# A change to a kernel

A Trainium2 kernel in raw Bass. Each change is traced through the code before it is run; then its result is given, and at the end why.

## The inputs

From the reference program:

~~~python
D_MODEL = 1024
BATCH = 1
SEQ = 512
DEPTH = 2
CHUNK = 64
Q_BLOCK = 128
N_MIXERS = 2
DIFF_HEADS = 8
DIFF_HEAD_DIM = D_MODEL // (2 * DIFF_HEADS)
SB_HEADS = 16
SB_HEAD_DIM = D_MODEL // SB_HEADS
N_GROUPS = 4
EXPERTS_PER_GROUP = 8
N_EXPERTS = N_GROUPS * EXPERTS_PER_GROUP
TOP_K = 2
EXPERT_HIDDEN = D_MODEL // 2
MOE_BLOCK = 128
RMS_EPS = 1e-6
SUBLN_EPS = 1e-5
MEM_LEN = 256
EPS = 1e-6
GLA_HEADS = 4
GLA_DV = 96
GLA_DK = 48
GLA_QK = GLA_HEADS * GLA_DK
GLA_WIDTH = GLA_HEADS * GLA_DV
GLA_GATE_RANK = 16
GLA_TAU = 16.0
GLA_CHUNK = 64
CONV_WIDTH = 256
CONV_K = 3
MLA_HEADS = 6
MLA_NOPE = 64
MLA_ROPE = 32
MLA_V = 64
MLA_Q_RANK = 256
MLA_KV_RANK = 256
MLA_WIDTH = MLA_HEADS * MLA_V
ROPE_BASE = 10000.0
D_MIX = GLA_WIDTH + CONV_WIDTH + MLA_WIDTH
MEM_HEADS = 4
MEM_HEAD_DIM = 128
MEM_INNER = MEM_HEADS * MEM_HEAD_DIM
IN_WIDTH = sum(IN_SPLITS)
_drawn_inputs = setup_inputs
def setup_inputs(seed=0):
    out = dict(first_inputs(seed))
    for name, value in second_inputs(seed + 1).items():
        if name != "x":
            out[name + "_2"] = value
    return out
def setup_inputs(seed=0):
    import zlib
    import numpy as np
    out = dict(_drawn_inputs(seed))
    spreads = {}
    factors = {'norm1_g': 3.373,
     'diff_lambda_k1': 8.0,
     'diff_lambda_q2': 8.0,
     'diff_subln_g': 3.934,
     'router_group_b': 5.185,
     'router_expert_b': 3.932,
     'gla_b_gate_2': 8.0,
     'gla_norm_2': 5.772,
     'mla_q_norm_2': 8.0,
     'mla_kv_norm_2': 8.0,
     'norm_xattn_2': 8.0,
     'norm_mem_2': 8.0,
     'norm_final_2': 2.826}
    for name, (base, spread) in spreads.items():
        noise = np.random.default_rng([zlib.crc32(name.encode()), seed]).standard_normal(out[name].shape)
        drawn = base * np.exp(spread * noise) if base else spread * noise
        out[name] = __import__('jax').numpy.asarray(drawn.astype(out[name].dtype))
    for name, factor in factors.items():
        out[name] = (out[name] * factor).astype(out[name].dtype)
    return out
~~~

## The kernel

This version passes the check below. Parts that the changes do not touch are left out, as marked.

~~~python
import math
from contextlib import ExitStack
import numpy as np
import concourse.bass as bass
from concourse import mybir
F32 = mybir.dt.float32
F32R = mybir.dt.float32r
I32 = mybir.dt.int32
ALU = mybir.AluOpType
ACT = mybir.ActivationFunctionType
AX = mybir.AxisListType.X
P = 128
D = 1024
S = 512
T = S // P
KD = D // P
DEPTH = 2
BANK = 512
BANKS = 8
SLOTS = 4
SLOT = 4096
NEG = -1e30
BIG = float(1 << 20)
DIFF_HEADS = 8
DIFF_LAMBDA_INIT = 0.8 - 0.6 * math.exp(0.0)
SB_HEADS = 16
HD = 64
GROUPS = 4
PER_GROUP = 8
EXPERTS = GROUPS * PER_GROUP
HIDDEN = 512
KH = HIDDEN // P
ROWS = 64
MORE_BLOCKS = 2 * S // ROWS
MAX_BLOCKS = EXPERTS + MORE_BLOCKS
MIN_PAIRS = EXPERTS // 2
MAX_PAIRS = MAX_BLOCKS // 2
TABLE = MAX_BLOCKS + 4
MEM = 256
MT = MEM // P
GH, GDK, GDV, CHUNK = 4, 48, 96, 64
GQK, GV = GH * GDK, GH * GDV
CW = 256
MH, NOPE, ROPE, MV = 6, 64, 32, 64
MQ = NOPE + ROPE
RANK = 256
XH, XD = 4, 128
IN_SPLITS = (GQK, GQK, GV, 16, GV, CW, CW, CW, CW, RANK, RANK, ROPE, MH * MV)
IN_WIDTH = sum(IN_SPLITS)
IN_AT = [sum(IN_SPLITS[:n]) for n in range(len(IN_SPLITS))]
(C_GQ, C_GK, C_GV, C_GLR, C_GGATE, C_CC, C_CB, C_CH, C_CGATE, C_CQ, C_CKV, C_KR, C_MGATE) = IN_AT
WHOLE = IN_WIDTH // BANK
TAIL = IN_WIDTH % BANK
IN_CHUNKS = [(BANK * n, BANK) for n in [4, 5] + list(range(4))]
AFTER_LATENTS, AFTER_TAIL, AFTER_NORM = 1, 2, 3
UNITS = {("qkv", 0): 3 * D // BANK, ("qkv", 1): 3 * D // BANK, ("attn_out", 0): D // BANK,
# ... lines 57 to 93 left out
    def __init__(self, kind, arg, fill, load, turn, residual, scaled, grouped, tiles_before, updates):
        self.kind, self.arg, self.fill, self.load, self.turn, self.residual = kind, arg, fill, load, turn, residual
        self.scaled, self.grouped, self.tiles_before = scaled, grouped, tiles_before
        self.updates = updates
# ... lines 98 to 110 left out
def diff_order():
    order = []
    for what, s in attention_steps(DIFF_HEADS, AHEAD, ()):
        if what == "turned" and s % MOD_EVERY in (MOD_FROM, MOD_FROM + 1) and s // MOD_EVERY < MOD_GROUPS - 1:
            order += [("mod" if s % MOD_EVERY == MOD_FROM else "mod_rest", s // MOD_EVERY + 1)]
        order += [("map0", s), ("map1", s)] if what == "scores" else [(what, s)]
    return order
def diff_fills():
    numbered = [what_s for what_s in diff_order() if what_s[0] != "mod_rest"]
    return {what_s: n for n, what_s in enumerate(numbered)}
# ... lines 121 to 137 left out
def gla_fill(stage, what, h, part=0):
    first = stage.fill + 16
    if what == "update":
        return first + 4 * h + part - (h > 0)
    if what == "scores":
        return first + 4 * h + 2 - (h > 0)
    return first + 4 * h + 6 - 3 * (h == GH - 1)
ROUNDER = 1.5 * 2.0 ** 23
_T0 = 6.28125
_T1 = float(np.float32(np.floor((2 * math.pi - _T0) * 2 ** 20) / 2 ** 20))
TURN = (_T0, _T1, 2 * math.pi - _T0 - _T1)
PI_BELOW = 3.1415925
AHEAD = 2
UNSCALED = ("mix", "xattn")
MOD_CHUNKS = 4
MOD_GROUPS = DEPTH * 6 * D // (MOD_CHUNKS * BANK)
MOD_EVERY = 6
MOD_FROM = 4
N_FIRST = 4
N_MIXER = 7
N_LATE = 2 + 4 + 9
# ... lines 159 to 212 left out
def build_program(nc, x, c, norm1_g, norm2_g, ada_w, ada_b, diff_w_in, diff_w_out,
# ... lines 214 to 220 left out
    TABLE_WIDTH = tables.shape[1]
    plan, last_reader = plan_stages()
    ctx = ExitStack()
    with ctx:
        def sbuf(name, shape, dtype=F32):
            return ctx.enter_context(nc.sbuf_tensor(name, shape, dtype))
        def semaphore(name):
            return ctx.enter_context(nc.semaphore(name))
        def twofold(name, shape):
            with nc.sbuf_tensor(name + "_rounded", [P, math.prod(shape[1:])], F32R) as rounded:
                pass
            return sbuf(name, shape), rounded
        XN, XN_R = twofold("normed_by_token", [P, T, D])
        HT, HT_R = twofold("normed_by_feature", [P, KD, S])
        BIGA, BIGA_R = twofold("projections", [P, T * 3136])
        RING, RING_R = twofold("weight_ring", [P, SLOTS, SLOT])
        X = sbuf("residual", [P, T, D])
        GB = sbuf("gates", [P, 2, D])
        SCR, SCR_R = twofold("scratch", [P, 6144])
        CON = sbuf("constants", [P, TABLE_WIDTH])
        COLS = sbuf("columns", [P, 4, KD])
        GCOL = sbuf("gain_columns", [P, 10, KD])
        PS = ctx.enter_context(nc.psum_tensor("banks", [P, BANKS, BANK], F32))
        QT = BIGA[:, 0:4096].rearrange("p (c s) -> p c s", c=8)
        KT = BIGA[:, 4096:8192].rearrange("p (c s) -> p c s", c=8)
        V = BIGA[:, 8192:12288].rearrange("p (t n) -> p t n", t=T)
        PR = BIGA[:, 0:T * IN_WIDTH].rearrange("p (t n) -> p t n", t=T)
        def const(name):
            a, n = table_at[name]
            return CON[:, a:a + n]
        ident = const("ident")
        ones = const("ones")
        SUMSQ = sbuf("sum_of_squares", [P, 32])
        RSTD = sbuf("reciprocal_rms", [P, 32])
        QUERY_SCALE = RSTD[:, 16:16 + T]
        MX = sbuf("row_max", [P, 4, 2])
        SUM = sbuf("row_sum", [P, 4, 2])
        RCP = sbuf("row_reciprocal", [P, 4, 2])
        LAMV = sbuf("lambda_vectors", [P, 4, HD])
        LAM = sbuf("lambda", [P, 8])
        SUBG = sbuf("subln_gain", [P, 2])
        MODC = sbuf("modulation_columns", [P, 4, KD])
        CCOL = sbuf("condition", [P, 4, KD])
        RW = sbuf("router_weights", [P, KD, GROUPS + EXPERTS])
        RB = sbuf("router_bias", [P, GROUPS + EXPERTS])
        WTS = sbuf("expert_weights", [P, 2, T])
        TABI = sbuf("slot_table", [P, 2, TABLE], I32)
        CTRL = sbuf("block_experts", [1, MAX_BLOCKS + 8], I32)
        ROWS_IN = sbuf("block_rows_in", [P, 1], I32)
        TICK = sbuf("carrier", [P, 1], I32)
        ROWS_OUT = sbuf("block_rows_out", [P, 1], I32)
        ROPES = sbuf("rope_tables", [P, 5, T, ROPE // 2])
        COS, SIN, ANGLE = ROPES[:, 0], ROPES[:, 1], ROPES[:, 2:5]
        CB = ROPES.rearrange("p a t n -> p (a t n)")[:, 0:KD * 32].rearrange("p (k n) -> p k n", k=KD)
        POSI = sbuf("positions", [P, T], I32)
        POSF = sbuf("positions_float", [P, T])
        SIN_T = [ANGLE[:, n] for n in range(3)]
        GW = LAMV[0:32].rearrange("p a n -> p (a n)")[:, 0:GQK]
        GN = RW[:, :, :].rearrange("p k n -> p (k n)")[:, 0:GDV]
        at = table_at["alibi"][0]
        CWT = CON[:, at:at + 3 * CW].rearrange("p (j n) -> p j n", j=3)
        RG = sbuf("rank_gains", [P, 2, 2])
        xn_d = nc.dram_tensor("xn_rows", [S, D], F32, kind="Internal").ap()
        mod_d = nc.dram_tensor("modulation", [DEPTH, 6 * D], F32, kind="Internal").ap()
        y_d = nc.dram_tensor("y_rows", [2 * S, D], F32, kind="Internal").ap()
        memory_d = nc.dram_tensor("memory_keys_values", [DEPTH, P, XH * MEM + MT * XH * XD], F32, kind="Internal").ap()
        bank_full = [semaphore(f"bank_full{n}") for n in range(BANKS)]
        bank_drained = [semaphore(f"bank_drained{n}") for n in range(BANKS)]
        slot_loaded = [semaphore(f"slot_loaded{n}") for n in range(SLOTS)]
        inputs_in = semaphore("inputs_in")
        dve_done = semaphore("dve_done")
        act_done = semaphore("act_done")
        pool_done = semaphore("pool_done")
        def full_wait(eng, n):
            eng.wait_ge(bank_full[n % BANKS], n // BANKS + 1)
        def drained_wait(eng, n):
            eng.wait_ge(bank_drained[n % BANKS], n // BANKS + 1)
        def free_wait(eng, n):
            if n >= BANKS:
                eng.wait_ge(bank_drained[n % BANKS], n // BANKS)
        def loaded_wait(eng, u):
            eng.wait_ge(slot_loaded[u % SLOTS], 16 * (u // SLOTS + 1))
        def bank(n):
            return PS[:, n % BANKS, :]
        def slot(u, width, k=KD):
            return RING[:, u % SLOTS, 0:k * width].rearrange("p (k n) -> p k n", k=k)
        def residual_wait(eng, stage, t=None):
            if stage.residual is None:
                return
            how, n = stage.residual
            tiles = range(T) if t is None else [t]
            if how == "updates":
                eng.wait_ge(residual_written, n - T + 1 + tiles[-1])
            else:
                for tile in tiles:
                    drained_wait(eng, n + 2 * tile)
                    drained_wait(eng, n + 2 * tile + 1)
        residual_written = semaphore("residual_written")
        act_prepared = semaphore("act_prepared")
        dve_prepared = semaphore("dve_prepared")
        sumsq_ready = semaphore("sumsq_ready")
        rstd_ready = semaphore("rstd_ready")
        xn_ready = semaphore("xn_ready")
        chunk_high = semaphore("chunk_high")
        chunk_low = semaphore("chunk_low")
        unit_low = semaphore("unit_low")
        mod_stored = [semaphore(f"mod_stored{n}") for n in range(2)]
        mod_columns_in = semaphore("mod_columns_in")
        mod_gates_in = semaphore("mod_gates_in")
        first_ada_in = [semaphore(f"first_ada_in{n}") for n in range(MOD_CHUNKS)]
        bias_row_in = semaphore("bias_row_in")
        mod_read = semaphore("mod_read")
        squares_ready = semaphore("squares_ready")
        group_sums = semaphore("group_sums")
        group_rstd = semaphore("group_rstd")
        group_normed = semaphore("group_normed")
        negmax_ready = semaphore("negmax_ready")
        diff_exp = semaphore("diff_exp")
        diff_ready = semaphore("diff_ready")
        z_full = semaphore("z_full")
        fail_ready = semaphore("fail_ready")
        chance_ready = semaphore("chance_ready")
        a_ready = semaphore("a_ready")
        fail_padded = semaphore("fail_padded")
        a_turned = semaphore("a_turned")
        a_copied = semaphore("a_copied")
        o_full = semaphore("o_full")
        o_drained = semaphore("o_drained")
        router_in = semaphore("router_in")
        group_shift = semaphore("group_shift")
        even_logits_out = semaphore("even_logits_out")
        group_exp = semaphore("group_exp")
        pair_diff = semaphore("pair_diff")
        pair_exp = semaphore("pair_exp")
        assigned = semaphore("assigned")
        one_hots = semaphore("one_hots")
        blocks_ready = semaphore("blocks_ready")
        xn_stored = semaphore("xn_stored")
        experts_over = semaphore("experts_over")
        expert_banks_over = semaphore("expert_banks_over")
        memory_in = semaphore("memory_in")
        memory_stored = semaphore("memory_stored")
        rows_back = [semaphore(f"rows_back{t}") for t in range(T)]
        weighted = semaphore("weighted")
        gain_in = semaphore("gain_in")
        mixer_in = semaphore("mixer_in")
        tail_split = semaphore("tail_split")
        mixer_up = semaphore("mixer_up")
        soft_in = semaphore("soft_in")
        soft_log = semaphore("soft_log")
        soft_ready = semaphore("soft_ready")
        decays_ready = semaphore("decays_ready")
        decayed = semaphore("decayed")
        pool_cleared = semaphore("pool_cleared")
        state_ready = semaphore("state_ready")
        gate_exp = semaphore("gate_exp")
        gate_reciprocal = semaphore("gate_reciprocal")
        conv_in = semaphore("conv_in")
        mixed = semaphore("mixed")
        angles = semaphore("angles")
        rope_ready = semaphore("rope_ready")
        late_inputs_in = semaphore("late_inputs_in")
        stored = semaphore("stored")
        PARTS = 6
        class Blocks:
            def __init__(self, layer):
                def s(name):
                    return semaphore(f"{name}_{layer}")
# ... lines 389 to 406 left out
        XG = SCR[:, 0:512]
        XGT = SCR[:, 512:1024].rearrange("p (j h s) -> p j h s", j=4, h=2)
        HID = SCR[:, 1024:1280]
        HIDT = SCR[:, 1280:1536].rearrange("p (j h s) -> p j h s", j=2, h=2)
        YB = SCR[:, 1536:2048]
        GE = SCR[:, 2048:2304]
        GR = SCR[:, 2304:2560]
        Y2 = [XN, HT.rearrange("p (t a) n -> p t (a n)", t=T)]
        PART = SLOT // 2
        PART_AT = [RING[:, n // 2, PART * (n % 2):PART * (n % 2 + 1)] for n in range(2 * SLOTS)]
# ... lines 417 to 419 left out
        MOD_ROW = [SCR[:, 4096 + BANK * n:4096 + BANK * (n + 1)] for n in range(2)]
        MOD_BIAS = GB[0:1].rearrange("p a n -> p (a n)")
        MOD_WIDTH = MOD_CHUNKS * BANK
        FIRST_ADA = [buf[:, n:n + SLOT].rearrange("p (k n) -> p k n", k=2) for buf, n in ((BIGA, 0), (BIGA, SLOT), (BIGA, 2 * SLOT), (SCR, 0))]
        MEM_W = [BIGA[:, SLOT * n:SLOT * (n + 1)].rearrange("p (k n) -> p k n", k=KD) for n in range(2)]
        MEMT = BIGA[:, 8192:10240].rearrange("p (t n) -> p t n", t=MT)
        MEM_OUT = BIGA[:, 8192:10240]
        MEM_K = MEM_OUT[:, 0:XH * MEM].rearrange("p (h s) -> p h s", h=XH)
        MEM_V = MEM_OUT[:, XH * MEM:].rearrange("p (t n) -> p t n", t=MT)
        MEMHT = BIGA[:, 10240:12288].rearrange("p (k s) -> p k s", k=KD)
        MEM_AT = 24
        QM = SCR[:, 0:2304].rearrange("p (t h n) -> p t h n", t=T, h=MH)
        KM = SCR[:, 2304:4608].rearrange("p (t h n) -> p t h n", t=T, h=MH)
        VM = SCR[:, 4608:6144].rearrange("p (t h n) -> p t h n", t=T, h=MH)
        XQT = BIGA[:, 0:2048].rearrange("p (h s) -> p h s", h=XH)
        XKT = BIGA[:, 2048:3072].rearrange("p (h s) -> p h s", h=XH)
        XV = BIGA[:, 3072:4096].rearrange("p (t n) -> p t n", t=MT)
        XKV = BIGA[:, 2048:4096]
        def SA(s):
            return SCR[:, 1024 * (s % 3):1024 * (s % 3 + 1)].rearrange("p (m n) -> p m n", m=2)
        def AT(s):
            return SCR[:, 3072 + BANK * (s % 2):3072 + BANK * (s % 2 + 1)]
        def SP1(stage, s):
            return GB.rearrange("p a n -> p (a n)")[:, BANK * (s % 3):BANK * (s % 3 + 1)]
        def AT1(stage, s):
            return HT[:, s % 2, :] if stage.kind == "latent" else SCR[:, BANK * (s % 2):BANK * (s % 2 + 1)]
        def LQT(h):
            return HT[:, 4 + h % 2, :]
        def LKT(h):
            return HT[:, 6 + h % 2, :]
        TAIL_RAW, TAIL_LOW, TAIL_HIGH = (buf[:, 4096 + KD * TAIL * n:4096 + KD * TAIL * (n + 1)].rearrange("p (k n) -> p k n", k=KD)
                                         for buf, n in ((SCR, 0), (SCR_R, 0), (SCR_R, 1)))
        TAIL_BY_FEATURE = SCR[0:TAIL, 4096 + 2 * KD * TAIL:4096 + 2 * KD * TAIL + S]
        LTT = XN[:, 0:2, :].rearrange("p a (b n) -> p (a b) n", b=2)
        LATENT_SQUARES = XN[:, 2:4, :].rearrange("p a (b n) -> p (a b) n", b=4)
        LATENT_AT = 8
        SOFT = SCR[:, 0:768].rearrange("p (t n) -> p t n", t=T)
        QD = SCR[:, 768:1536].rearrange("p (t n) -> p t n", t=T)
        KI = SCR[:, 1536:2304].rearrange("p (t n) -> p t n", t=T)
        KE = SCR[:, 2304:3072].rearrange("p (t n) -> p t n", t=T)
        GLA_SQUARES = SCR[:, 1536:1536 + T * GV]
        GLT = SCR[:, 3072:3584]
        DEC = SCR[:, 3584:3616]
        GQT = HT[:, 0:4, :]
        GKT = HT[:, 4:8, :]
# ... lines 465 to 467 left out
        def GAT(h):
            return SCR[:, 3616 + BANK * (h % 2):3616 + BANK * (h % 2 + 1)].rearrange("p (t n) -> p t n", t=T)
        def GST(h):
            return GB.rearrange("p a n -> p (a n)")[:, 768 * (h % 2):768 * (h % 2 + 1)].rearrange("p (j n) -> p j n", j=8)
        GATES = ((C_GGATE, GV), (C_CGATE, CW), (C_MGATE, MH * MV))
        PIECES = len(GATES) * T * 2
        def gate_piece(n):
            j, t, half = n // (2 * T), n // 2 % T, n % 2
            at, width = GATES[j]
            width //= 2
            first = (GV if j == 1 else 0) + half * width
            return j, t, slice(half * width, (half + 1) * width), PR[:, t, at + half * width:at + (half + 1) * width], XN[:, t, first:first + width]
        def normed_after(stage):
            return T if stage.kind == "otrans" else T * (2 + stage.turn)
        def squares_before(stage):
            return T + 2 * stage.turn + (stage.kind == "gla")
        def soft_base(stage):
            return DIFF_HEADS * T + stage.turn * (MH + XH) * T + (MH * T if stage.kind == "xattn" else 0)
        ROUTE = {}
        at = 0
        for name, dims in (("logits", (T, 36)), ("gmax", (T,)), ("gshift", (T, 4)), ("gexp", (T, 4)), ("gsum", (T,)),
# ... lines 489 to 492 left out
                           ("assign1", (T, 32)), ("assign2", (T, 32)), ("assigned", (T, 32)), ("rank", (T, 32)),
# ... lines 494 to 507 left out
        def RT(name):
            return ROUTE[name]
        OUTS = GROUPS + EXPERTS
        HALF_ROWS = [slice(HD * m, HD * m + OUTS) for m in range(2)]
        def gains(stage):
            which, layer = stage.arg
            if which == "first1":
                return X, T, COLS[:, 1, :], COLS[:, 0, :]
            if which == "first2":
                return X, T, COLS[:, 3, :], COLS[:, 2, :]
            return X, T, GCOL[:, {"mix": 4, "xattn": 6}[which] + layer, :], None
        def lane_columns(stage, k):
            if stage.arg[0] == "first2":
                h, j = divmod(k, KD // 2)
                return slice(BANK * h + j, BANK * (h + 1), KD // 2)
            return slice(k, D, KD)
        def mod_group(g):
            return g // 3, slice(g % 3 * MOD_CHUNKS * BANK, (g % 3 + 1) * MOD_CHUNKS * BANK)
        def ada_rows(g, i):
            layer, cols = mod_group(g)
            return by_row(ada_w[layer], cols.start, cols.stop)[:, 2 * i:2 * i + 2, :]
        def group_stored(eng, g):
            eng.wait_ge(mod_stored[g % 2], 16 * (g // 2 + 1))
        STICK_STEPS = SB_HEADS // 2 * T
        STICK_AHEAD = 3
        LAST_DIAGONAL = const("alibi")
        STICK_PAD = S + 1
        xn_flat = XN.rearrange("p t n -> p (t n)")
        FAIL = [xn_flat[:, 2 * STICK_PAD * n:2 * STICK_PAD * (n + 1)].rearrange("p (m n) -> p m n", m=2) for n in range(3)]
        CHANCE = [SCR[:, 1024 * n:1024 * (n + 1)].rearrange("p (m n) -> p m n", m=2) for n in range(4)]
        A_TURNED = [SCR[:, 4096 + 1024 * n:4096 + 1024 * (n + 1)] for n in range(2)]
        def stick_scores(s):
            return PS[:, 2 * (s % 2):2 * (s % 2) + 2, 0:P * (s % T + 1)]
        STICK_TURNED = PS[:, 4:6, :].rearrange("p b n -> p (b n)")
        def soft_plan(stage):
            if stage.kind == "latent":
                order = attention_steps(MH, AHEAD, ("turn_q", "turn_k"))
                return order, MH, float(MQ) ** -0.5, lambda i: P * (i + 1), MV, GV + CW
            order = attention_steps(XH, AHEAD, ())
            return order, XH, float(XD) ** -0.5, lambda i: MEM, XD, 0
        def scale_of(stage, r, scale):
            return scale if stage.kind == "latent" else QUERY_SCALE[:, r % T:r % T + 1]
        def by_row(w, n0, n1):
            return w[:, n0:n1].rearrange("(p k) n -> p k n", p=P)
        def by_chunk(w, n0, n1):
            return w[:, n0:n1].rearrange("(k p) n -> p k n", p=P)
        def weight_loads(stage):
            loads = whole_loads(stage)
            return [load for unit in loads for load in (unit, None)] if stage.units else loads
# ... lines 557 to 578 left out
        HT_HIGH = SCR_R[:, 0:KD * S].rearrange("p (k s) -> p k s", k=KD)
        HT_LOW = HT_R.rearrange("p (k s) -> p k s", k=KD)
        def unit_width(stage, i):
            return BANK
        def rounded_slot(u, width):
            return RING_R[:, (u % SLOTS) * SLOT:(u % SLOTS) * SLOT + KD * width].rearrange("p (k n) -> p k n", k=KD)
        def product_after(stage, steps=1):
            after = [p for p in plan[plan.index(stage):] if p.kind != "memory"][steps]
            return after if after.units else None
        def stage_of(kind, layer):
            return next(stage for stage in plan if (stage.kind, stage.arg) == (kind, layer))
# ... lines 590 to 592 left out
            def bias_row(g):
                layer, cols = mod_group(g)
                sp.dma_start(MOD_BIAS, ada_b[layer:layer + 1, cols]).then_inc(bias_row_in, 16)
# ... lines 596 to 601 left out
            def load_early(stage, units):
                for i in units:
                    width, k, src = whole_loads(stage)[i]
                    u = stage.load + 2 * i
                    full_wait(sp, last_reader[u - SLOTS])
                    sp.dma_start(slot(u, width, k), src).then_inc(slot_loaded[u % SLOTS], 16)
                    loaded_early.add(u)
            for stage in plan:
                layer = stage.arg
                def modulation_columns(layer, quarters):
                    for q, part in quarters:
                        columns, row = MODC[:, q, :], mod_d[layer, part * D:(part + 1) * D]
                        if q < 2:
                            sp.dma_start(columns, row.rearrange("(p k) -> p k", p=P)).then_inc(mod_columns_in, 16)
                        else:
                            sp.dma_start(columns.rearrange("p (h k) -> p h k", h=2), row.rearrange("(h p k) -> p h k", h=2, p=P)).then_inc(mod_columns_in, 16)
                def modulation_gates(layer):
                    for which, part in enumerate((2, 5)):
                        sp.dma_start(GB[:, which, :], mod_d[layer, part * D:(part + 1) * D].partition_broadcast(P)).then_inc(mod_gates_in, 16)
# ... lines 621 to 706 left out
                    def expert_parts(e):
                        e = e if isinstance(e, int) else bass.ds(e, 1)
                        if isinstance(e, int):
                            e = slice(e, e + 1)
                        gate, up = (w[layer, e].rearrange("a (h p k) n -> h p (a k) n", h=2, p=P) for w in (expert_w_gate, expert_w_up))
                        down = expert_w_down[layer, e].rearrange("a (h p k) n -> h p (a k) n", h=2, p=P)
                        return gate[0], gate[1], up[0], up[1], down[0], down[1]
                    def part_at(slot_of, k):
                        return PART_AT[slot_of].rearrange("p (k n) -> p k n", k=k)
# ... lines 716 to 739 left out
        def _(pe):
            def fill_done(last, n):
                last.then_inc(bank_full[n % BANKS], 1)
            pe.wait_ge(inputs_in, 16 * N_FIRST)
            for stage in plan:
# ... lines 745 to 747 left out
                def mod_bias(n, g):
                    pe.wait_ge(bias_row_in, 16 * (g + 1))
                    for m in range(MOD_CHUNKS):
                        pe.matmul(bank(n)[32 * m:32 * (m + 1), :], ones[0:1, 0:32], MOD_BIAS[:, m * BANK:(m + 1) * BANK], start=True, stop=False, skip_group_check=True)
                def mod_unit(n, i, w):
                    for k in range(2):
                        for m in range(MOD_CHUNKS):
                            last = pe.matmul(bank(n)[32 * m:32 * (m + 1), :], CB[:, 2 * i + k, :], w[:, k, m * BANK:(m + 1) * BANK],
                                             start=False, stop=i == MOD_CHUNKS - 1 and k == 1, skip_group_check=True)
                    return last
                def logit_products(route, m):
                    n = route.fill
                    if m == 0:
                        free_wait(pe, n)
                        pe.wait_ge(router_in, 96 * (route.arg + 1))
                    for k in (2 * m, 2 * m + 1):
                        drained_wait(pe, n - KD + k)
                    for k in (2 * m, 2 * m + 1):
                        last = pe.matmul(bank(n)[HALF_ROWS[k % 2], :], RW[:, k, :], HT[:, k, :], start=m == 0, stop=m == KD // 2 - 1, skip_group_check=True)
                    return last
# ... lines 768 to 789 left out
                def unit_ready(i):
                    loaded_wait(pe, u0 + 2 * i + 1)
                    pe.wait_ge(unit_low, stage.units_before + i + 1)
                    return rounded_slot(u0 + 2 * i + 1, unit_width(stage, i)), rounded_slot(u0 + 2 * i, unit_width(stage, i))
                def chunk_ready(k):
                    pe.wait_ge(chunk_high, stage.splits_before + k + 1)
                    pe.wait_ge(chunk_low, stage.splits_before + k + 1)
                def split_fill(n, out_ap, left, right):
                    free_wait(pe, n)
                    for k in range(KD):
                        if n == f0:
                            chunk_ready(k)
                        (left_high, left_low), (right_high, right_low) = left(k), right(k)
                        pe.matmul(out_ap, left_high, right_high, start=k == 0, stop=False)
                        pe.matmul(out_ap, left_low, right_high, start=False, stop=False)
                        last = pe.matmul(out_ap, left_high, right_low, start=False, stop=k == KD - 1)
                    fill_done(last, n)
# ... lines 807 to 879 left out
                if stage.kind == "stick":
                    for n in range(f0 - BANKS, f0):
                        drained_wait(pe, n)
                    for r in range(STICK_STEPS + STICK_AHEAD + 1):
# ... lines 884 to 901 left out
                        if s >= 0:
# ... lines 903 to 906 left out
                            for kt in range(i + 1):
                                for m in range(2):
                                    last = pe.matmul(PS[HD * m:HD * (m + 1), 6 + c % 2, i * P:(i + 1) * P], V[:, kt, (2 * c + m) * HD:(2 * c + m + 1) * HD],
                                                     A_TURNED[s % 2][:, (2 * kt + m) * P:(2 * kt + m + 1) * P], start=kt == 0, stop=kt == i, skip_group_check=True)
                            last.then_inc(o_full, 1)
                if stage.kind in ("otrans", "mtrans", "xtrans"):
# ... lines 913 to 952 left out
                if stage.kind == "route":
# ... lines 954 to 958 left out
                    for t in range(T):
                        last = pe.matmul(bank(f0 + 1)[:, t * OUTS:(t + 1) * OUTS], RT("by_feature")[rows, t * P:(t + 1) * P], const("both_halves")[rows, :], start=True, stop=True)
                    fill_done(last, f0 + 1)
                    free_wait(pe, f0 + 2)
                    pe.wait_ge(assigned, layer + 1)
                    a = RT("assigned")
                    for t in range(T):
                        for j in range(t + 1):
                            pe.matmul(bank(f0 + 2)[:, t * EXPERTS:(t + 1) * EXPERTS], const("before") if j == t else ones, a[:, j, :], start=j == 0, stop=j == t)
                    for t in range(T):
                        last = pe.matmul(bank(f0 + 2)[:, T * EXPERTS:(T + 1) * EXPERTS], ones, a[:, t, :], start=t == 0, stop=t == T - 1)
# ... lines 970 to 985 left out
                if stage.kind == "experts":
                    s = blocks[layer]
                    def rows_by_feature():
                        for j in range(4):
                            last = pe.transpose(PS[:, 0, j * P:(j + 1) * P], XG[:, j::4], ident)
                        last.then_inc(s.rows_turned, 1)
# ... lines 992 to 997 left out
                    with pe.Fori(0, n_pairs) as b:
                        for i in range(2):
                            pe.wait_ge(s.rows_ready, 2 * b + (i + 1))
                            for n in range(4):
# ... lines 1002 to 1004 left out
                                for j in range(4):
                                    for half in range(2):
                                        last = pe.matmul(PS[ROWS * half:ROWS * (half + 1), 1 + n // 2, 0:HIDDEN // 2], XGT[:, j, h, :],
                                                         w[:, j, HIDDEN // 2 * half:HIDDEN // 2 * (half + 1)],
                                                         start=h == 0 and j == 0, stop=h == 1 and j == 3, skip_group_check=True)
                                last.then_inc(s.used, 1)
                            pe.wait_ge(s.gathered, 32 * b + (16 * i + 32))
# ... lines 1012 to 1018 left out
                            for h in range(2):
                                w = PART_AT[PARTS * i + 4 + h].rearrange("p (k n) -> p k n", k=2)
                                pe.wait_ge(s.loaded[PARTS * i + 4 + h], 16 * b + 16)
                                for j in range(2):
                                    for half in range(2):
                                        last = pe.matmul(PS[ROWS * half:ROWS * (half + 1), 4, :], HIDT[:, j, h, :], w[:, j, BANK * half:BANK * (half + 1)],
                                                         start=h == 0 and j == 0, stop=h == 1 and j == 1, skip_group_check=True)
                                last.then_inc(s.used, 1)
                    pe.wait_ge(expert_banks_over, 2 * (layer + 1))
# ... lines 1028 to 1070 left out
                if stage.kind in ("latent", "xattn"):
# ... lines 1072 to 1080 left out
                    for (what, s), n in made.items():
# ... lines 1082 to 1087 left out
                        if what == "scores":
                            L = span(i)
# ... lines 1090 to 1188 left out
        def _(act):
            own = [0]
            def settle(instruction):
                own[0] += 1
                instruction.then_inc(act_done, 1)
                act.wait_ge(act_done, own[0])
            def drained(instruction, n):
                instruction.then_inc(bank_drained[n % BANKS], 1)
            def unit_high(stage, i):
                if i == stage.units:
                    return
                u, width = stage.load + 2 * i, unit_width(stage, i)
                loaded_wait(act, u)
                if u + 1 >= SLOTS:
                    full_wait(act, last_reader[u + 1 - SLOTS])
                act.copy(rounded_slot(u + 1, width), slot(u, width)).then_inc(slot_loaded[(u + 1) % SLOTS], 16)
# ... lines 1205 to 1222 left out
            for stage in plan:
# ... lines 1224 to 1227 left out
                def squares(stage):
                    for t in range(T):
                        residual_wait(act, stage, t)
                        last = act.activation(XN[:, t, :], X[:, t, :], ACT.Square, accum_out=SUMSQ[:, t:t + 1])
                    last.then_inc(sumsq_ready, 1)
                def memory_out():
                    before = [p for p in plan[:plan.index(stage)] if p.kind == "xkv"][-1]
                    for t in range(MT):
                        n = before.fill + XH + t
                        full_wait(act, n)
                        drained(act.copy(MEM_V[:, t, :], bank(n)), n)
                    for n in range(before.fill, before.fill + XH + MT):
                        drained_wait(act, n)
                    act.dma_start(memory_d[before.arg], MEM_OUT).then_inc(memory_stored, 16)
                if stage.kind == "memory":
                    act.wait_ge(memory_in, 48 * (layer + 1))
# ... lines 1244 to 1286 left out
                if stage.kind == "diff":
                    made = {what_s: f0 + n for what_s, n in diff_fills().items()}
                    steps = DIFF_HEADS * T
                    for r in range(steps + AHEAD + 1):
# ... lines 1291 to 1297 left out
                        if r < steps:
                            L = P * (r % T + 1)
# ... lines 1300 to 1309 left out
                if stage.kind == "stick":
                    for r in range(STICK_STEPS + STICK_AHEAD + 2):
                        if r < STICK_STEPS:
                            L = P * (r % T + 1)
# ... lines 1314 to 1323 left out
                        if 0 <= s < STICK_STEPS:
                            L = 2 * P * (s % T + 1)
# ... lines 1326 to 1389 left out
                if stage.kind == "combine":
# ... lines 1391 to 1399 left out
                    for j in range(XH):
                        full_wait(act, before.fill + j)
                        drained(act.copy(MEM_K[:, j, :], bank(before.fill + j)[:, 0:MEM]), before.fill + j)
                if stage.kind == "project":
# ... lines 1404 to 1443 left out
                    def turned_q(r):
                        if stage.kind == "latent" and r % T == 0 and r < steps:
                            nq = made["turn_q", r]
                            full_wait(act, nq)
                            if r >= 2 * T:
                                full_wait(act, made["scores", r - T - 1])
                            drained(act.copy(LQT(r // T)[0:MQ, :], bank(nq)[0:MQ, :]), nq)
# ... lines 1451 to 1507 left out
        def _(pool):
            own = [0]
            def settle(instruction):
                own[0] += 1
                instruction.then_inc(pool_done, 1)
                pool.wait_ge(pool_done, own[0])
            def rstd(n, width, eps, ready, at=0):
                settle(pool.tensor_scalar(RSTD[:, at:at + n], SUMSQ[:, at:at + n], 1.0 / width, eps, ALU.mult, ALU.add))
                pool.tensor_tensor(RSTD[:, at:at + n], RSTD[:, at:at + n], const("minus_half")[:, 0:n], ALU.pow).then_inc(ready, 1)
            def silu_piece(stage, n):
                j, t, cols, gate, room = gate_piece(n)
                pool.wait_ge(gate_reciprocal, PIECES * stage.turn + n + 1)
                settle(pool.tensor_tensor(gate, gate, room, ALU.mult))
                if j == 0:
                    by_head = gate.rearrange("p (h n) -> p h n", h=GH // 2)
                    settle(pool.tensor_tensor(by_head, by_head, GN[:, :].unsqueeze(1).to_broadcast([P, GH // 2, GDV]), ALU.mult))
                if j == 1:
                    settle(pool.tensor_tensor(gate, gate, PR[:, t, C_CB + cols.start:C_CB + cols.stop], ALU.mult))
            def store_group(g):
                layer, cols = mod_group(g)
                pool.dma_start(mod_d[layer, cols].rearrange("(j n) -> j n", j=MOD_CHUNKS), MOD_ROW[g % 2][0:P:32, :]).then_inc(mod_stored[g % 2], 16)
            pool.wait_ge(inputs_in, 16 * N_FIRST)
            for stage in plan:
# ... lines 1531 to 1569 left out
                if stage.kind == "experts":
# ... lines 1571 to 1574 left out
                    def gather(rows=ROWS_IN[:, 0:1]):
                        pool.indirect_dma_start(out=XG, out_offset=None, in_=xn_halves, in_offset=bass.IndirectOffsetOnAxis(ap=rows, axis=0),
                                                bounds_check=2 * S - 1, oob_is_err=False).then_inc(s.gathered, 16)
                    pool.wait_ge(blocks_ready, layer + 1)
                    gather(TABI[:, 0, 0:1])
# ... lines 1580 to 1588 left out
                    with pool.Fori(0, n_pairs) as b:
                        for i in range(2):
# ... lines 1591 to 1604 left out
                            pool.indirect_dma_start(out=y_halves, out_offset=bass.IndirectOffsetOnAxis(ap=ROWS_OUT[:, 0:1], axis=0), in_=YB, in_offset=None,
                                                    bounds_check=4 * S - 1, oob_is_err=False).then_inc(s.scattered, 16)
                    pool.wait_ge(s.scattered, 32 * n_pairs + 16)
                    pool.wait_ge(s.gathered, 32 * n_pairs + 32)
# ... lines 1609 to 1611 left out
        def _(dve):
            own = [0]
            def settle(instruction):
                own[0] += 1
                instruction.then_inc(dve_done, 1)
                dve.wait_ge(dve_done, own[0])
            def drained(instruction, n):
                instruction.then_inc(bank_drained[n % BANKS], 1)
            def unit_low_half(stage, i):
                if i == stage.units:
                    return
                u, width = stage.load + 2 * i, unit_width(stage, i)
                loaded_wait(dve, u + 1)
                dve.tensor_tensor(rounded_slot(u, width), slot(u, width), rounded_slot(u + 1, width).bitcast(F32), ALU.subtract).then_inc(unit_low, 1)
            def chunk_low_half(product, k):
                dve.wait_ge(chunk_high, product.splits_before + k + 1)
                dve.tensor_tensor(HT_LOW[:, k, :], HT[:, k, :], HT_HIGH[:, k, :].bitcast(F32), ALU.subtract).then_inc(chunk_low, 1)
# ... lines 1629 to 1632 left out
            settle(dve.tensor_tensor(CCOL[:, 2, :], CCOL[:, 3, :], CCOL[:, 0, :], ALU.mult))
            dve.tensor_copy(CB, CCOL[:, 2, :].unsqueeze(2).to_broadcast([P, KD, 32])).then_inc(dve_prepared, 1)
            for stage in plan:
                f0, layer = stage.fill, stage.arg
                def shift_and_gain(layer, q):
                    dve.tensor_copy(COLS[:, q, :], MODC[:, q, :])
                    return dve.scalar_tensor_tensor(COLS[:, q + 1, :], MODC[:, q + 1, :], 1.0, GCOL[:, q + layer, :], ALU.add, ALU.mult)
# ... lines 1640 to 1702 left out
                if stage.kind == "diff":
# ... lines 1704 to 1708 left out
                    for r in range(steps + 1):
# ... lines 1710 to 1717 left out
                        if r < steps:
# ... lines 1719 to 1726 left out
                            for m in range(2):
                                drained_wait(dve, made[f"map{m}", r])
                            dve.tensor_reduce(MX[:, r % 3, :], SA(r)[:, :, 0:L], AX, ALU.max, negate=True).then_inc(negmax_ready, 1)
                        s = r - 1
                        if s >= 0:
                            L = P * (s % T + 1)
# ... lines 1733 to 1740 left out
                if stage.kind == "stick":
# ... lines 1742 to 1746 left out
                    for s in range(STICK_STEPS):
                        L = P * (s % T + 1)
# ... lines 1749 to 1756 left out
                if stage.kind == "otrans":
# ... lines 1758 to 1763 left out
                    for t in range(T):
                        o = XN[:, t, :].rearrange("p (h n) -> p h n", h=DIFF_HEADS)
                        r = RSTD[:, t * DIFF_HEADS:(t + 1) * DIFF_HEADS].unsqueeze(2).to_broadcast([P, DIFF_HEADS, P])
                        dve.tensor_tensor(o, o, r, ALU.mult).then_inc(group_normed, 1)
                if stage.kind in ("otrans", "mtrans", "xtrans"):
# ... lines 1769 to 1798 left out
                if stage.kind == "route":
                    def over(name, n, inner=None):
                        v = RT(name).unsqueeze(2)
                        return v.to_broadcast([P, T, n])
                    def first_of(values, top, hot, mark, n):
                        rev = const("rev")[:, 0:n].unsqueeze(1).to_broadcast([P, T, n])
                        settle(dve.tensor_tensor(RT(hot[0]), values, over(top, n), ALU.is_ge))
                        settle(dve.tensor_tensor(RT(hot[0]), RT(hot[0]), rev, ALU.mult))
                        settle(dve.reduce_max(RT(mark), RT(hot[0]), AX))
                        settle(dve.tensor_tensor(RT(hot[1]), RT(hot[0]), over(mark, n), ALU.is_equal))
# ... lines 1809 to 1811 left out
                    logits = RT("logits")
                    drained(dve.tensor_tensor(logits, bank(f0 + 1)[:, 0:T * 36].rearrange("p (t n) -> p t n", t=T), RB[:, :].unsqueeze(1).to_broadcast([P, T, 36]), ALU.add), f0 + 1)
                    drained_wait(dve, f0 + 1)
                    group_logits = logits[:, :, 0:GROUPS]
# ... lines 1816 to 1818 left out
                    settle(dve.tensor_tensor(RT("masked"), logits[:, :, GROUPS:].rearrange("p t (g e) -> p t g e", g=GROUPS),
                                             RT("group").unsqueeze(3).to_broadcast([P, T, GROUPS, PER_GROUP]), ALU.mult))
                    settle(dve.reduce_sum(RT("elogits"), RT("masked").rearrange("p t g e -> p t e g"), AX))
                    settle(dve.reduce_max(RT("top1"), RT("elogits"), AX))
# ... lines 1823 to 1826 left out
                    dve.tensor_tensor(RT("gap"), RT("top2"), RT("top1"), ALU.subtract).then_inc(pair_diff, 1)
                    for name, hot in (("assign1", "hot1"), ("assign2", "hot2")):
                        settle(dve.tensor_tensor(RT(name).rearrange("p t (g e) -> p t g e", g=GROUPS),
                                                 RT("group").unsqueeze(3).to_broadcast([P, T, GROUPS, PER_GROUP]),
                                                 RT(hot).unsqueeze(2).to_broadcast([P, T, GROUPS, PER_GROUP]), ALU.mult))
                    dve.tensor_tensor(RT("assigned"), RT("assign1"), RT("assign2"), ALU.add).then_inc(assigned, 1)
                    dve.wait_ge(group_exp, layer + 1)
# ... lines 1834 to 1840 left out
                    full_wait(dve, f0 + 2)
                    dve.tensor_copy(RT("rank"), bank(f0 + 2)[:, 0:T * EXPERTS].rearrange("p (t n) -> p t n", t=T))
                    drained(dve.tensor_copy(RT("count"), bank(f0 + 2)[:, T * EXPERTS:(T + 1) * EXPERTS]), f0 + 2)
                    drained_wait(dve, f0 + 2)
                    def whole_blocks(to, rows):
                        settle(dve.tensor_scalar(to, rows, 1.0 / ROWS, (1 - ROWS) / (2.0 * ROWS), ALU.mult, ALU.add))
                        settle(dve.tensor_scalar_add(to, to, ROUNDER))
                        settle(dve.tensor_scalar_add(to, to, -ROUNDER))
                    settle(dve.tensor_scalar_add(RT("nblocks"), RT("count"), -1.0))
                    whole_blocks(RT("nblocks"), RT("nblocks"))
                    settle(dve.tensor_scalar_max(RT("nblocks"), RT("nblocks"), 0.0))
                    settle(dve.tensor_tensor_scan(RT("upto"), ones[:, 0:EXPERTS], RT("nblocks"), 0.0, ALU.mult, ALU.add))
                    settle(dve.tensor_tensor(RT("first"), RT("upto"), RT("nblocks"), ALU.subtract))
                    settle(dve.scalar_tensor_tensor(RT("first"), RT("first"), EXPERTS - 1.0, const("iota")[:, 0:EXPERTS], ALU.add, ALU.subtract))
                    whole_blocks(RT("over"), RT("rank"))
                    settle(dve.scalar_tensor_tensor(RT("place"), RT("over"), -float(ROWS), RT("rank"), ALU.mult, ALU.add))
                    settle(dve.tensor_tensor(RT("blockof"), RT("over"), RT("first").unsqueeze(1).to_broadcast([P, T, EXPERTS]), ALU.add))
                    settle(dve.scalar_tensor_tensor(RT("blockof"), RT("over"), 0.5, RT("blockof"), ALU.is_gt, ALU.mult))
                    settle(dve.tensor_tensor(RT("blockof"), RT("blockof"), const("iota")[:, 0:EXPERTS].unsqueeze(1).to_broadcast([P, T, EXPERTS]), ALU.add))
                    for j in range(2):
                        for of, value in (("places_of", "place"), ("blocks_of", "blockof")):
                            settle(dve.tensor_tensor(RT("picked"), RT(f"assign{j + 1}"), RT(value), ALU.mult))
                            settle(dve.reduce_sum(RT(of)[:, j, :], RT("picked"), AX))
                    for t in range(T):
                        for j in range(2):
                            dve.tensor_scalar(RT("places")[:, 2 * t + j, :].rearrange("p (h s) -> p h s", h=2), const("iota").unsqueeze(1).to_broadcast([P, 2, ROWS]),
                                              RT("places_of")[:, j, t:t + 1], None, ALU.is_equal)
                            last = dve.tensor_scalar(RT("blocks")[:, 2 * t + j, :], const("iota")[:, 0:TABLE], RT("blocks_of")[:, j, t:t + 1],
                                                     const("row_id")[:, 2 * t + j:2 * t + j + 1], ALU.is_equal, ALU.mult)
                    last.then_inc(one_hots, 1)
                    upto, past, pairs = RT("upto")[0:1, :], RT("past")[0:1], RT("pairs")[0:1, :]
                    settle(dve.tensor_tensor(past, upto.unsqueeze(1).to_broadcast([1, MORE_BLOCKS, EXPERTS]),
                                             const("iota")[0:1, 0:MORE_BLOCKS].unsqueeze(2).to_broadcast([1, MORE_BLOCKS, EXPERTS]), ALU.is_le))
                    settle(dve.reduce_sum(RT("expert")[0:1, :], past, AX))
                    settle(dve.tensor_scalar_min(RT("expert")[0:1, :], RT("expert")[0:1, :], float(EXPERTS - 1)))
                    dve.tensor_copy(CTRL[0:1, 1:1 + EXPERTS], const("iota")[0:1, 0:EXPERTS])
                    dve.tensor_copy(CTRL[0:1, 1 + EXPERTS:1 + MAX_BLOCKS], RT("expert")[0:1, :])
                    settle(dve.tensor_scalar(pairs, upto[:, EXPERTS - 1:EXPERTS], 0.5, MIN_PAIRS + 0.25, ALU.mult, ALU.add))
                    settle(dve.tensor_scalar_add(pairs, pairs, ROUNDER))
                    settle(dve.tensor_scalar_add(pairs, pairs, -ROUNDER))
# ... lines 1881 to 1889 left out
                    settle(dve.tensor_tensor(RT("source"), RT("source"), RT("target"), ALU.add))
                    half = const("second_half").to_broadcast([P, TABLE])
                    dve.scalar_tensor_tensor(TABI[:, 0, :], RT("source"), 2.0, half, ALU.mult, ALU.add)
                    dve.scalar_tensor_tensor(TABI[:, 1, :], RT("target"), 2.0, half, ALU.mult, ALU.add).then_inc(blocks_ready, 1)
# ... lines 1894 to 1928 left out
                def rotate(dst1, dst2, x1, x2, cos, sin, tmp):
                    for out_ap, a, table in ((tmp[0], x1, cos), (tmp[1], x2, sin), (tmp[2], x2, cos), (tmp[3], x1, sin)):
                        last = dve.tensor_tensor(out_ap, a, table, ALU.mult)
                    settle(last)
                    settle(dve.tensor_tensor(dst1, tmp[0], tmp[1], ALU.subtract))
                    return dve.tensor_tensor(dst2, tmp[2], tmp[3], ALU.add)
# ... lines 1935 to 1983 left out
                if stage.kind == "latent_up":
                    gb = GB.rearrange("p a n -> p (a n)")
                    tmp = [gb[:, m * 96:(m + 1) * 96].rearrange("p (h n) -> p h n", h=MH) for m in range(4)]
                    full_wait(dve, f0)
                    dve.tensor_copy(KM[:, :, :, NOPE:], PR[:, :, C_KR:C_KR + ROPE].unsqueeze(2).to_broadcast([P, T, MH, ROPE])).then_inc(mixer_up, 1)
                    for t in range(T):
                        for j in range(2):
# ... lines 1991 to 2008 left out
                    def turned_k(r):
                        if stage.kind == "latent" and r % T == 0 and r < steps:
                            nk = made["turn_k", r]
                            full_wait(dve, nk)
                            if r >= 2 * T:
                                full_wait(dve, made["scores", r - T - 1])
                            drained(dve.tensor_copy(LKT(r // T)[0:MQ, :], bank(nk)[0:MQ, :]), nk)
# ... lines 2016 to 2116 left out
_INPUTS = ["x", "c", "norm1_g", "norm2_g", "ada_w", "ada_b", "diff_w_in", "diff_w_out", "diff_lambda_q1", "diff_lambda_k1",
# ... lines 2118 to 2122 left out
def kernel(**inputs):
# ... lines 2124 to 2129 left out
    for name, a in given.items():
        arrays[f"in_{name}"] = a
        args[name] = nc.dram_tensor(f"in_{name}", a.shape, mybir.dt.from_np(a.dtype), kind="ExternalInput").ap()
    out = nc.dram_tensor("out_0", (1, S, D), F32, kind="ExternalOutput").ap()
# ... lines 2134 to 2137 left out
~~~

## The check

Each version is built for the chip and then run in the instruction-level simulator with its race detector on. The run must end, and the outputs must be finite and agree with the reference within bounds. A version can fail by a data race, a semaphore race, a deadlock, NaN or inf, wrong values, a read of memory that it has not written, or a refusal by the build. The simulator fills memory that was never written with NaN and refuses most reads of bytes that still belong to an earlier tile. The race detector takes semaphore waits and drains, with what follows from them, as order. Queue order serves between TensorE's matmuls and transposes, except in the row-tile case below; on another engine it does not order a compute instruction's write after an earlier compute instruction's read, whatever the distance. It also counts as data races, when nothing orders them, two engines on one PSUM bank and 32-partition quadrant, reads included; two matmuls from different row tiles of one tiling mode into one bank and quadrant; and two Pool instructions in which different Q7 cores both read or both write the same 16 partitions, the cores being counted from each operand's start partition. A wait on an engine's compute instruction covers its earlier compute instructions. Most reads of SBUF or PSUM bytes last written under another tensor's name are refused, padding included.

## Change 1, to the kernel above

~~~diff
--- before.py
+++ after.py
@@ -490,7 +490,7 @@
                            ("masked", (T, 4, 8)), ("elogits", (T, 8)), ("top1", (T,)), ("first1", (T, 8)), ("mark1", (T,)),
                            ("hot1", (T, 8)), ("rest", (T, 8)), ("top2", (T,)), ("first2", (T, 8)), ("mark2", (T,)),
                            ("hot2", (T, 8)), ("gap", (T,)), ("gapexp", (T,)), ("total", (T,)), ("share", (T,)),
-                           ("assign1", (T, 32)), ("assign2", (T, 32)), ("assigned", (T, 32)), ("rank", (T, 32)),
+                           ("assign1", (T, 32)), ("assign2", (T, 32)), ("assigned", (T + 1, 32)), ("rank", (T, 32)),
                            ("count", (32,)), ("nblocks", (32,)), ("upto", (32,)), ("first", (32,)), ("over", (T, 32)),
                            ("place", (T, 32)), ("blockof", (T, 32)), ("picked", (T, 32)), ("places_of", (2, T)),
                            ("blocks_of", (2, T)), ("places", (2 * T, P)), ("blocks", (2 * T, TABLE)), ("empty", (TABLE,)),
@@ -959,14 +959,14 @@
                     for t in range(T):
                         last = pe.matmul(bank(f0 + 1)[:, t * OUTS:(t + 1) * OUTS], RT("by_feature")[rows, t * P:(t + 1) * P], const("both_halves")[rows, :], start=True, stop=True)
                     fill_done(last, f0 + 1)
+                    ranks = bank(f0 + 2)[:, 0:(T + 1) * EXPERTS]
                     free_wait(pe, f0 + 2)
                     pe.wait_ge(assigned, layer + 1)
                     a = RT("assigned")
+                    pe.matmul(ranks, const("before"), a.rearrange("p t n -> p (t n)"), start=True, stop=False, skip_group_check=True)
                     for t in range(T):
-                        for j in range(t + 1):
-                            pe.matmul(bank(f0 + 2)[:, t * EXPERTS:(t + 1) * EXPERTS], const("before") if j == t else ones, a[:, j, :], start=j == 0, stop=j == t)
-                    for t in range(T):
-                        last = pe.matmul(bank(f0 + 2)[:, T * EXPERTS:(T + 1) * EXPERTS], ones, a[:, t, :], start=t == 0, stop=t == T - 1)
+                        later = ranks[:, (t + 1) * EXPERTS:].rearrange("p (t n) -> p t n", n=EXPERTS)
+                        last = pe.matmul(later, ones, a[:, t, :].unsqueeze(1).to_broadcast([P, T - t, EXPERTS]), start=False, stop=t == T - 1, skip_group_check=True)
                     fill_done(last, f0 + 2)
                     pe.wait_ge(xn_ready, stage.tiles_before - T)
                     for m in range(KD // 2):
@@ -1812,6 +1812,7 @@
                     logits = RT("logits")
                     drained(dve.tensor_tensor(logits, bank(f0 + 1)[:, 0:T * 36].rearrange("p (t n) -> p t n", t=T), RB[:, :].unsqueeze(1).to_broadcast([P, T, 36]), ALU.add), f0 + 1)
                     drained_wait(dve, f0 + 1)
+                    dve.memset(RT("assigned")[:, T, :], 0.0)
                     group_logits = logits[:, :, 0:GROUPS]
                     settle(dve.reduce_max(RT("gmax"), group_logits, AX))
                     dve.tensor_tensor(RT("gshift"), group_logits, over("gmax", GROUPS), ALU.subtract).then_inc(group_shift, 1)
@@ -1829,7 +1830,7 @@
                         settle(dve.tensor_tensor(RT(name).rearrange("p t (g e) -> p t g e", g=GROUPS),
                                                  RT("group").unsqueeze(3).to_broadcast([P, T, GROUPS, PER_GROUP]),
                                                  RT(hot).unsqueeze(2).to_broadcast([P, T, GROUPS, PER_GROUP]), ALU.mult))
-                    dve.tensor_tensor(RT("assigned"), RT("assign1"), RT("assign2"), ALU.add).then_inc(assigned, 1)
+                    dve.tensor_tensor(RT("assigned")[:, 0:T, :], RT("assign1"), RT("assign2"), ALU.add).then_inc(assigned, 1)
                     dve.wait_ge(group_exp, layer + 1)
                     settle(dve.reduce_sum(RT("gsum"), RT("gexp"), AX))
                     settle(dve.reciprocal(RT("gweight"), RT("gsum")))
~~~

### Trace

1. The hunks, in order.
- Hunk 1: `"assigned"` in the ROUTE table grows from (T, 32) to (T + 1, 32), 128 to 160 fp32 columns; every later ROUTE entry moves up by 32 columns.
- Hunk 2 (TensorE): `ranks` is columns 0:160 of `bank(f0 + 2)`. Fourteen matmuls give way to one `start=True` matmul over 160 columns and four accumulating ones with a broadcast moving operand. `free_wait`, the wait on `assigned` and `fill_done` stay.
- Hunk 3 (VectorE): a new `dve.memset(RT("assigned")[:, T, :], 0.0)`.
- Hunk 4 (VectorE): the add writes `RT("assigned")[:, 0:T, :]` and still increments `assigned`.

2. Does the arithmetic match the old ranks? Old: column block t held `before`ᵀ·a[t] plus `ones`ᵀ·a[j] for j < t; block T held the sum of `ones`ᵀ·a[t] over all four tiles. New first matmul: block t gets `before`ᵀ·a[t] for t = 0..3, block 4 gets `before`ᵀ·0 = 0. Then the loop:
- t = 0: `later` is columns 32:160, 4 blocks; the operand is broadcast to `T - t` = 4 copies. Blocks 1..4 gain `ones`ᵀ·a[0].
- t = 1: columns 64:160, 3 blocks, 3 copies.
- t = 2: columns 96:160, 2 blocks, 2 copies.
- t = 3: columns 128:160, 1 block, 1 copy, `stop=True`.
Block 2 ends as `before`ᵀ·a[2] + a[0] + a[1] column sums, as before; block 4 ends as the four sums. The values are small whole numbers, so the order of addition changes nothing. Shapes agree on every trip.

3. Do the written-bits allow this accumulation? The Trainium skill, "PSUM — Partial Sum Buffer", states that a matmul with the first flag clears the bits of the whole bank on the quadrants it writes and sets them on its own columns, and that a later matmul without the flag adds where the bit is set. The old output was `bank(f0 + 2)[:, ...]` on all 128 partitions, and `ranks` is too. The single `start=True` matmul sets columns 0:160; all four later outputs lie inside 32:160. No second start is issued in this bank before `fill_done(last, f0 + 2)`. The page's warning about two open groups does not apply, since one group is open. 160 fp32 columns are 640 bytes of a 2 KiB bank.

4. Are the later matmuls ordered after the first? All five use the 128-row stationary operands `const("before")` and `ones`, one row tile, and the check grants queue order between TensorE instructions in that case. `fill_done` rides on the t = 3 matmul and covers the earlier four.

5. Is the broadcast moving operand legal? `a[:, t, :].unsqueeze(1).to_broadcast([P, T - t, EXPERTS])` has dim 0 over the partitions, a middle dim of step 0 and a contiguous inner run of 32 fp32 in SBUF. The Trainium skill, "SBUF — State Buffer", describes an operand as a start address with step and count pairs, later dims being element steps along the partition; step 0 rereads the same 32 elements and stays inside the row. At most 128 moving elements, under 512. On a zero step in a TensorE moving operand in particular, the Trainium skill does not say. The encoding holds it; a builder check remains a possibility that the printed lines cannot settle. The output `later` is a contiguous range viewed as 3-D, of the same shape as the moving operand. The groups overlap with a partial-range `stop`, and each matmul carries `skip_group_check=True`.

6. Is `a.rearrange("p t n -> p (t n)")` a valid merge? The construction of the ROUTE views is left out (lines 494 to 507). The table gives dims (5, 32) at a running offset `at`; the printed `RT("assign1").rearrange` and similar treat the views as dense. A dense (5, 32) view merges into 160 contiguous columns.

7. Who writes block T before TensorE reads it? The memset, through the same `RT("assigned")` view, so under the same tensor name as blocks 0..3. It carries no increment. The add `dve.tensor_tensor(RT("assigned")[:, 0:T, :], ...).then_inc(assigned, 1)` follows on the same engine, and a wait on an engine's compute instruction covers its earlier compute instructions. TensorE waits with `pe.wait_ge(assigned, layer + 1)`: value 1 in layer 0, value 2 in layer 1, one increment per route stage. Read after write is closed for both layers. The add writes columns 0:128 of the entry and the memset 128:160, disjoint.

8. Does the memset overwrite bytes still in use? It stands after `drained_wait(dve, f0 + 1)`, a wait on the logits add, which covers all earlier VectorE instructions. That add reads `bank(f0 + 1)`, filled from `RT("by_feature")`, itself made from `bank(f0)`, whose products wait `drained_wait(pe, n - KD + k)` on the transposed norm of this stage. Earlier stages' use of the backing buffer therefore lies upstream of this wait. The 32 columns of the memset are those `"rank"` began at before the change. In layer 1, the layer 0 TensorE read of block T finished before `full_wait(dve, f0 + 2)` of layer 0, which VectorE passed long before. The next neighbour, `reduce_max(RT("gmax"), group_logits, AX)`, touches other columns.

9. Could the memset be early against another user of those columns within the route stage? ROUTE entries take distinct ranges from the running offset. `RT("by_feature")` is read by the fill of `bank(f0 + 1)`, complete by the time the logits add has drained that bank. Its placement is left out, but the order holds wherever it lies.

10. Does the shift of 32 columns (128 bytes per partition) break anything? `rank`, `count`, `places`, `blocks` and the rest are reached by name, so they move together. The buffer behind ROUTE and the tail of the table are left out; the total cannot be formed, and the growth is small.

11. Readers of the bank. `dve.tensor_copy(RT("rank"), bank(f0 + 2)[:, 0:T * EXPERTS]...)` reads 0:128 and the count copy reads 128:160, both after `full_wait(dve, f0 + 2)`, the same columns as before. One fill is signalled, so the bank count is unchanged. The removed loops held no waits. Among the printed lines, `RT("assigned")` has no reader other than TensorE.

12. Weighing. The sums, the written-bits, the semaphore counts and the bank readers all close. The riskiest new access is the TensorE read of block T of `assigned`, written by an unsignalled memset; `pe.wait_ge(assigned, layer + 1)` on the later add closes it. What stays possible, not certain: a build refusal of the zero-step moving operand, then an overlap at the end of the shifted ROUTE area. The forecast is that the version passes.

Verdict before the run: it passes the check (chance of passing: 85 in 100).

### Result

The version passed the check. It also gave the right result on a Trainium2 chip.

## Why change 1 passed

A near version produced NaN or inf:

~~~text
NonfiniteError: y_rows has 116736 nan elements, 89.0625%
~~~

From that version to this one (the hunks that bear on the fault; one other is left out):

~~~diff
--- before.py
+++ after.py
@@ -491,5 +491,5 @@
                            ("hot1", (T, 8)), ("rest", (T, 8)), ("top2", (T,)), ("first2", (T, 8)), ("mark2", (T,)),
                            ("hot2", (T, 8)), ("gap", (T,)), ("gapexp", (T,)), ("total", (T,)), ("share", (T,)),
-                           ("assign1", (T, 32)), ("assign2", (T, 32)), ("assigned", (T, 32)), ("rank", (T, 32)),
+                           ("assign1", (T, 32)), ("assign2", (T, 32)), ("assigned", (T + 1, 32)), ("rank", (T, 32)),
                            ("count", (32,)), ("nblocks", (32,)), ("upto", (32,)), ("first", (32,)), ("over", (T, 32)),
                            ("place", (T, 32)), ("blockof", (T, 32)), ("picked", (T, 32)), ("places_of", (2, T)),
@@ -964,9 +964,8 @@
                     pe.wait_ge(assigned, layer + 1)
                     a = RT("assigned")
+                    pe.matmul(ranks, const("before"), a.rearrange("p t n -> p (t n)"), start=True, stop=False, skip_group_check=True)
                     for t in range(T):
                         later = ranks[:, (t + 1) * EXPERTS:].rearrange("p (t n) -> p t n", n=EXPERTS)
-                        pe.matmul(later, ones, a[:, t, :].unsqueeze(1).to_broadcast([P, T - t, EXPERTS]), start=t == 0, stop=t == T - 1, skip_group_check=True)
-                    pe.matmul(ranks[:, 0:EXPERTS], const("before"), a[:, 0, :], start=True, stop=True, skip_group_check=True)
-                    last = pe.matmul(ranks[:, EXPERTS:T * EXPERTS], const("before"), a[:, 1:, :].rearrange("p t n -> p (t n)"), start=False, stop=True, skip_group_check=True)
+                        last = pe.matmul(later, ones, a[:, t, :].unsqueeze(1).to_broadcast([P, T - t, EXPERTS]), start=False, stop=t == T - 1, skip_group_check=True)
                     fill_done(last, f0 + 2)
                     pe.wait_ge(xn_ready, stage.tiles_before - T)
@@ -1814,4 +1813,5 @@
                     drained(dve.tensor_tensor(logits, bank(f0 + 1)[:, 0:T * 36].rearrange("p (t n) -> p t n", t=T), RB[:, :].unsqueeze(1).to_broadcast([P, T, 36]), ALU.add), f0 + 1)
                     drained_wait(dve, f0 + 1)
+                    dve.memset(RT("assigned")[:, T, :], 0.0)
                     group_logits = logits[:, :, 0:GROUPS]
                     settle(dve.reduce_max(RT("gmax"), group_logits, AX))
~~~

The weak place is the accumulation in `bank(f0 + 2)`. The Trainium skill, "PSUM — Partial Sum Buffer", gives the rule: a start matmul clears the written-bits of the whole bank on the quadrants it writes, and a later matmul without start overwrites where the bit is clear.

This version issues one start, `pe.matmul(ranks, const("before"), ..., start=True)`, over columns 0:160. The four `later` matmuls (32:160, 64:160, 96:160, 128:160) land on set bits and add. The fifth block of `"assigned"`, zeroed by the memset, lets that start cover the count columns.

The near version summed into 32:160 first, then issued `pe.matmul(ranks[:, 0:EXPERTS], ..., start=True, stop=True)`, which cleared those bits. Its last matmul, on `ranks[:, EXPERTS:T * EXPERTS]` with `start=False`, overwrote 32:128. Ranks of tiles 1 to 3 lost the earlier tiles' counts, so tokens of different tiles got the same place and block.

The message names only `y_rows`: 116736 is 89.0625% of 131072, or 114 of 128 rows of 1024. Likely those rows were never scattered and kept their NaN fill; the lines that build the slot table are partly left out. The near version on the chip: not run.

The original kernel also had several starts in this bank, but each block's group ended before the next start.

The trace in hindsight. Step 3 decided it: one `start=True` matmul over 0:160, with no second start before `fill_done(last, f0 + 2)`. Step 2's column ranges and step 1's fourteen matmuls (10 + 4) recount correctly.

Steps 6, 8, 9 and 10 rested on the left-out ROUTE construction: dense views, distinct ranges, the backing buffer. Step 8 inferred the source of `RT("by_feature")` from left-out lines. Step 4's 128 rows follow from the printed `const`, which slices `CON` over all partitions.

The pass settles both doubts of step 12: the build accepts the zero-step moving operand, and the shifted ROUTE area shows no overlap. The chip run shows the right result with that operand.

To carry over. When matmuls into overlapping column ranges of one PSUM bank, on the same quadrants, are merged or reordered, list every `start=True` on those quadrants in issue order and check that none falls between a column's first write and a later `start=False` add to it. One start that spans all the columns, padded with zeroed input where needed, keeps every later add an add.
